# A change to a kernel

A Trainium2 kernel in Tile. Each change is traced through the code before it is run; then its result is given, and at the end why.

## The inputs

From the reference program:

~~~python
D_MODEL = 1024
BATCH = 1
SEQ = 256
DEPTH = 2
GRID_W = 64
CTX_LEN = 256
N_MIXERS = 2
N_LRU_LAYERS = (DEPTH + N_MIXERS - 1) // N_MIXERS
N_ATTN_LAYERS = DEPTH // N_MIXERS
D_RNN = D_MODEL
N_LRU_BLOCKS = 8
LRU_BLOCK = D_RNN // N_LRU_BLOCKS
CONV_W = 4
LRU_C = 8.0
HEAD_DIM = 64
N_HEADS = D_MODEL // HEAD_DIM
N_KV_HEADS = 4
KV_GROUP = N_HEADS // N_KV_HEADS
ROPE_THETA = 10000.0
Q_BLOCK = 128
N_EXPERTS = 16
N_EXPERT_GROUPS = 4
EXPERTS_PER_GROUP = N_EXPERTS // N_EXPERT_GROUPS
TOP_K = 2
EXPERT_FF = 512
N_MOD = 6
EPS = 1e-6
kernel_name = "hybrid_rglru_gqa_grouped_moe_dit"
~~~

The reference program's inputs, by name, type and shape:

~~~text
x: float32 [1, 256, 1024]
c: float32 [1, 1024]
ctx: float32 [1, 256, 1024]
c_ctx: float32 [1024]
ada_w: float32 [2, 1024, 6144]
ada_b: float32 [2, 6144]
norm_mix_w: float32 [2, 1024]
norm_ffn_w: float32 [2, 1024]
lru_in_w: float32 [1, 1024, 2048]
lru_conv_w: float32 [1, 4, 1024]
lru_conv_b: float32 [1, 1024]
lru_gate_a_w: float32 [1, 2, 8, 128, 128]
lru_gate_a_b: float32 [1, 2, 1024]
lru_gate_x_w: float32 [1, 2, 8, 128, 128]
lru_gate_x_b: float32 [1, 2, 1024]
lru_lambda: float32 [1, 2, 1024]
lru_out_w: float32 [1, 1024, 1024]
attn_qkv_w: float32 [1, 1024, 1536]
attn_q_norm_w: float32 [1, 64]
attn_k_norm_w: float32 [1, 64]
attn_o_w: float32 [1, 1024, 1024]
router_w: float32 [1024, 16]
router_b: float32 [16]
moe_w1: float32 [2, 16, 1024, 512]
moe_w3: float32 [2, 16, 1024, 512]
moe_w2: float32 [2, 16, 512, 1024]
~~~

## The kernel

This version passes the check below. Parts that the changes do not touch are left out, as marked.

~~~python
from contextlib import ExitStack
import concourse.bass as bass
import concourse.tile as tile
from concourse import mybir
from concourse._compat import with_exitstack
F32 = mybir.dt.float32
BF16 = mybir.dt.bfloat16
I32 = mybir.dt.int32
AF = mybir.ActivationFunctionType
ALU = mybir.AluOpType
AX = mybir.AxisListType
ET = mybir.EngineType
D = 1024
NK = 8
E = 16
FF = 512
EPS = 1e-6
NW = 6
FAR = 8192
C_ID, C_LT, C_IO, C_D2, C_D4 = 0, 128, 256, 384, 512
C_COS, C_SIN = 640, 768
C_LM = 896
C_P = 912
C_J = 913
C_CG = 916
C_N = 980
@with_exitstack
def hybrid_kernel(ctx: ExitStack, tc: tile.TileContext, x, c, ctxt, c_ctx, ada_w, ada_b, norm_mix_w, norm_ffn_w,
                  lru_in_w, lru_conv_w, lru_conv_b, lru_gate_a_w, lru_gate_a_b, lru_gate_x_w, lru_gate_x_b,
                  lru_lambda, lru_out_w, attn_qkv_w, attn_q_norm_w, attn_k_norm_w, attn_o_w,
                  router_w, router_b, moe_w1, moe_w3, moe_w2, cf, out, dbg=None):
    nc = tc.nc
    PSUM = bass.MemoryType.PSUM
    cp = ctx.enter_context(tc.tile_pool(name="const", bufs=1))
    wp = ctx.enter_context(tc.tile_pool(name="weights", bufs=NW))
    ps = ctx.enter_context(tc.tile_pool(name="psum", bufs=8, space=PSUM))
    dp = ctx.enter_context(tc.tile_pool(name="dram", bufs=1, space=bass.MemoryType.DRAM))
    def bank(name="bank"):
        return ps.tile([128, 512], F32, tag="bank", name=name)
    def show(name, ap):
        if dbg is not None and name in dbg:
            nc.gpsimd.dma_start(dbg[name], ap)
    jobs = []
    live = {}
    state = {"sent": 0}
    def kview(w, n0, n1):
        return w[:, n0:n1].rearrange("(k p) f -> p k f", p=128)
    def add_job(key, parts):
        jobs.append((key, parts))
    def send():
        if state["sent"] >= len(jobs):
            return
        key, parts = jobs[state["sent"]]
        state["sent"] += 1
        t = wp.tile([128, 4096], F32, tag="w", name="w")
        for lo, hi, src in parts:
            dst = t[:, lo:hi]
            nd = len(src.shape)
            if nd == 3:
                dst = dst.rearrange("p (a b) -> p a b", a=src.shape[1])
            nc.sync.dma_start(dst, src)
        live[key] = t
    def take(key):
        return live[key]
    def done(key):
        live.pop(key)
        send()
    def ada_job(i, n):
        add_job(("ada", i, n), [(0, 4096, kview(ada_w[i], n * 512, n * 512 + 512))])
    for n in range(4):
        ada_job(0, n)
    iw = lru_in_w[0]
    for h in range(2):
# ... lines 74 to 79 left out
            ])
        for n in range(4):
            ada_job(0, 4 + 4 * h + n)
    for n in range(4):
        ada_job(1, n)
    for h in range(2):
        add_job(("out", h), [(0, 4096, lru_out_w[0][h * 512:(h + 1) * 512].rearrange("(k p) f -> p k f", p=128))])
    for n in range(4, 12):
        ada_job(1, n)
    def moe_jobs(i):
        for e in range(E):
            add_job(("w1", i, e), [(0, 4096, kview(moe_w1[i][e], 0, FF))])
            add_job(("w3", i, e), [(0, 4096, kview(moe_w3[i][e], 0, FF))])
            add_job(("w2", i, e), [(0, 4096, moe_w2[i][e].rearrange("(k p) f -> p k f", p=128))])
    moe_jobs(0)
    for n in (2, 0, 1):
        add_job(("qkv", n), [(0, 4096, kview(attn_qkv_w[0], n * 512, n * 512 + 512))])
    for h in range(2):
        add_job(("o", h), [(0, 4096, attn_o_w[0][h * 512:(h + 1) * 512].rearrange("(k p) f -> p k f", p=128))])
    moe_jobs(1)
    cst = cp.tile([128, C_N], F32, name="cst")
    nc.scalar.dma_start(cst, cf)
    ident = cst[:, C_ID:C_ID + 128]
    crow = cp.tile([16, 128], F32, name="crow")
    nc.scalar.dma_start(crow[0:8, :], c_ctx.rearrange("(k p) -> k p", p=128))
    nc.scalar.dma_start(crow[8:16, :], c[0].rearrange("(k p) -> k p", p=128))
    xr = cp.tile([128, 4, D], F32, name="xr")
    nc.scalar.dma_start(xr[:, 0:2, :], ctxt[0].rearrange("(a p) d -> p a d", p=128))
    nc.scalar.dma_start(xr[:, 2:4, :], x[0].rearrange("(a p) d -> p a d", p=128))
    for _ in range(NW):
        send()
    v1 = cp.tile([128, 128], F32, name="v1")
    v2 = cp.tile([128, 128], F32, name="v2")
    nc.gpsimd.memset(v2, 0.0)
    def rows(t, at, src):
        n = src.shape[0]
        nc.scalar.dma_start(t[at:at + n, :], src)
# ... lines 117 to 124 left out
    rw = cp.tile([128, NK, E], F32, name="rw")
    nc.scalar.dma_start(rw, router_w.rearrange("(k p) e -> p k e", p=128))
    rb = cp.tile([128, E], F32, name="rb")
    nc.scalar.dma_start(rb, router_b.unsqueeze(0).to_broadcast([128, E]))
    qkw = cp.tile([128, 2, 64], F32, name="qkw")
    nc.scalar.dma_start(qkw[:, 0, :], attn_q_norm_w.to_broadcast([128, 64]))
    nc.scalar.dma_start(qkw[:, 1, :], attn_k_norm_w.to_broadcast([128, 64]))
    eps = cp.tile([128, 1], F32, name="eps")
    nc.vector.memset(eps, EPS)
    pt = bank()
    nc.tensor.transpose(pt[:, 0:16], crow, ident[0:16, 0:16])
    st = cp.tile([128, NK, 32], F32, name="st")
# ... lines 137 to 142 left out
    vt = cp.tile([128, 256], F32, name="vt")
# ... lines 144 to 147 left out
    lt_b = cp.tile([128, 128], BF16, name="lt_b")
    nc.vector.tensor_copy(lt_b, cst[:, C_LT:C_LT + 128])
    io_b = cp.tile([128, 128], BF16, name="io_b")
    nc.vector.tensor_copy(io_b, cst[:, C_IO:C_IO + 128])
    dup_b = cp.tile([128, 256], BF16, name="dup_b")
    nc.vector.tensor_copy(dup_b, cst[:, C_D2:C_D2 + 256])
    ones_b = cp.tile([128, 128], BF16, name="ones_b")
    nc.vector.memset(ones_b, 1.0)
    adT = [cp.tile([128, 48, 2], F32, name=f"adT{i}") for i in range(2)]
    adx = ctx.enter_context(tc.tile_pool(name="adx", bufs=2))
    def ada(i, n):
        w = take(("ada", i, n)).rearrange("p (k f) -> p k f", k=NK)
        pa = bank()
        for r in range(2):
            for g in range(4):
                nc.tensor.matmul(pa[32 * g:32 * g + 32, :], st[:, 4 * r + g, :], w[:, 4 * r + g, :],
                                 start=r == 0, stop=r == 1, skip_group_check=True, tile_position=(0, 32 * g))
        done(("ada", i, n))
        ra = adx.tile([128, 512], F32, tag="ra", name="ra")
        nc.scalar.activation(ra, pa, AF.Copy)
        pb = bank()
        for q in range(4):
            nc.tensor.transpose(pb[:, q * 128:(q + 1) * 128], ra[:, q * 128:(q + 1) * 128], ident)
        rs = adx.tile([128, 4, 2], F32, tag="rs", name="rs")
        nc.vector.tensor_reduce(rs, pb.rearrange("p (q g j) -> p q j g", q=4, g=4)[:, :, 0:2, :], AX.X, ALU.add)
        nc.vector.tensor_add(adT[i][:, 4 * n:4 * n + 4, :], rs,
                             adab[:, i * 48 + 4 * n:i * 48 + 4 * n + 4].unsqueeze(2).to_broadcast([128, 4, 2]))
    SH_M, SC_M, G_M, SH_F, SC_F, G_F = range(6)
    def vec(i, m):
        return adT[i][:, m * 8:m * 8 + 8, :]
    def scale_vec(i, m, gain0, name):
        t = cp.tile([128, NK, 2], F32, name=name)
        g = vt[:, gain0 + i * 8:gain0 + i * 8 + 8].unsqueeze(2).to_broadcast([128, NK, 2])
        nc.vector.scalar_tensor_tensor(t, vec(i, m), 1.0, g, ALU.add, ALU.mult)
        return t
    def spread(dst, v, j):
        for h in range(2):
            pb = bank()
            for k in range(4):
                nc.tensor.matmul(pb[:, k * 128:(k + 1) * 128], v[:, 4 * h + k, j:j + 1].to_broadcast([128, 128]),
                                 ident, start=True, stop=True)
            nc.scalar.activation(dst[:, h * 512:(h + 1) * 512], pb, AF.Copy)
    def rstds(pool, srcs, junk):
        n = len(srcs)
        ss = pool.tile([128, 4], F32, tag="ss", name="ss")
        for a, s in enumerate(srcs):
            nc.scalar.activation(junk, s, AF.Square, accum_out=ss[:, a:a + 1])
        nc.scalar.activation(ss[:, 0:n], ss[:, 0:n], AF.Sqrt, bias=eps, scale=1.0 / D)
        rr = pool.tile([128, 4], F32, tag="rr", name="rr")
        nc.vector.reciprocal(rr[:, 0:n], ss[:, 0:n])
        return rr
    def mixer_in(pool, i, hT):
        junk = pool.tile([128, D], F32, tag="junk", name="junk", bufs=1)
        rr = rstds(pool, [xr[:, a, :] for a in range(4)], junk)
        A = scale_vec(i, SC_M, 96, f"am{i}")
        B = vec(i, SH_M)
        for j in range(2):
            xn = pool.tile([128, 2, D], F32, tag="xn", name="xn")
            for a in range(2):
                nc.vector.tensor_scalar(xn[:, a, :], xr[:, 2 * j + a, :], rr[:, 2 * j + a:2 * j + a + 1], None, ALU.mult)
            for k in range(NK):
                pb = bank()
                for a in range(2):
                    nc.tensor.transpose(pb[:, a * 128:(a + 1) * 128], xn[:, a, k * 128:(k + 1) * 128], ident)
                dst = hT[:, k, j * 256:(j + 1) * 256]
                if k % 2:
                    nc.scalar.activation(dst, pb[:, 0:256], AF.Identity, bias=B[:, k, j:j + 1], scale=A[:, k, j:j + 1])
                else:
                    nc.vector.tensor_scalar(dst, pb[:, 0:256], A[:, k, j:j + 1], B[:, k, j:j + 1], ALU.mult, ALU.add)
    def residual(pool, i, m, chunk, pbs, gb):
        for h in range(2):
            sl = slice(h * 512, h * 512 + 512)
            t = pool.tile([128, 512], F32, tag="rt", name="rt")
            nc.vector.tensor_mul(t, pbs[h], gb[chunk // 2][:, sl])
            nc.vector.tensor_add(xr[:, chunk, sl], xr[:, chunk, sl], t)
    for n in range(4):
        ada(0, n)
    k8 = cp.tile([128, 16], F32, name="k8")
    k8n = cp.tile([128, 16], F32, name="k8n")
    k4 = cp.tile([128, 16], F32, name="k4")
    sw = cp.tile([128, 4, 16], F32, name="sw")
    def lambda_terms():
        nl, w, s, s2 = (sw[:, a, :] for a in range(4))
# ... lines 231 to 248 left out
    with tc.tile_pool(name="big0", bufs=1) as bp:
        hT = bp.tile([128, NK, 512], F32, name="hT")
        yT = bp.tile([128, NK, 512], F32, name="yT")
        with tc.tile_pool(name="n0", bufs=2) as n0:
            mixer_in(n0, 0, hT)
        show("hT0", hT)
        with tc.tile_pool(name="m0", bufs=1) as mp:
            upad = [mp.tile([128, 2, 260], F32, name=f"upad{a}") for a in range(2)]
            for a in range(2):
                nc.gpsimd.memset(upad[a], 0.0)
            def front(b):
                w = take(("in", b // 4)).rearrange("p (k f) -> p k f", k=NK)
                cs = slice((b % 4) * 128, (b % 4) * 128 + 128)
                pu = bank()
                for k in range(NK):
                    nc.tensor.matmul(pu, w[:, k, cs], hT[:, k, :], start=k == 0, stop=k == NK - 1)
                if b % 4 == 3:
                    done(("in", b // 4))
                up = upad[b % 2]
                nc.scalar.activation(up[:, :, 2:258], pu.rearrange("p (s t) -> p s t", s=2), AF.Copy)
                uc = mp.tile([128, 512], F32, tag="uc", name="uc", bufs=2)
                ucv = uc.rearrange("p (s t) -> p s t", s=2)
                nc.vector.tensor_scalar(ucv, up[:, :, 0:256], convw[:, b:b + 1], convb[:, b:b + 1], ALU.mult, ALU.add)
                for k in range(1, 4):
                    nc.vector.scalar_tensor_tensor(ucv, up[:, :, k:k + 256], convw[:, k * 8 + b:k * 8 + b + 1], ucv,
                                                   ALU.mult, ALU.add)
                return uc
            def gate_mm(b, uc):
                g = take("gates").rearrange("p (m d n e) -> p m d n e", m=2, d=2, n=8)
                r = {}
                for m in range(2):
                    for d in range(2):
                        pg = bank()
                        nc.tensor.matmul(pg, g[:, m, d, b, :], uc, start=True, stop=True)
                        t = mp.tile([128, 512], F32, tag=f"g{m}{d}", name=f"g{m}{d}")
                        bias = (gab, gxb)[m][:, d * 8 + b:d * 8 + b + 1]
                        nc.scalar.activation(t, pg, AF.Sigmoid, bias=bias)
                        r[m, d] = t
                if b == 7:
                    done("gates")
                return r
            def back(b, uc, r, pg):
                e = {}
                for d in range(2):
                    col = d * 8 + b
                    e[d] = mp.tile([128, 512], F32, tag=f"e{d}", name=f"e{d}")
                    nc.scalar.activation(e[d], r[0, d], AF.Exp, scale=k8n[:, col:col + 1])
                    nc.scalar.activation(r[0, d], r[0, d], AF.Tanh, scale=k4[:, col:col + 1])
                gl = mp.tile([128, 512], F32, tag="gl", name="gl")
                nc.scalar.activation(gl, pg, AF.Gelu_apprx_tanh)
                for d in range(2):
                    nc.scalar.activation(r[0, d], r[0, d], AF.Sqrt)
                hs = {}
                for d in range(2):
                    nc.vector.tensor_mul(r[1, d], r[1, d], uc)
                    nc.vector.scalar_tensor_tensor(r[0, d], e[d], 1.0, r[0, d], ALU.add, ALU.mult)
                    nc.vector.tensor_mul(r[1, d], r[1, d], r[0, d])
                    h = mp.tile([128, 512], F32, tag=f"h{d}", name=f"h{d}")
                    if d == 0:
                        nc.vector.tensor_tensor_scan(h, e[d], r[1, d], 0.0, ALU.mult, ALU.add)
                    else:
                        nc.vector.tensor_tensor_scan(h[:, 255::-1], e[d][:, 255::-1], r[1, d][:, 255::-1], 0.0,
                                                     ALU.mult, ALU.add)
                        nc.vector.tensor_tensor_scan(h[:, 511:255:-1], e[d][:, 511:255:-1], r[1, d][:, 511:255:-1],
                                                     h[:, 0:1], ALU.mult, ALU.add)
                    hs[d] = h
                nc.vector.tensor_add(hs[0], hs[0], hs[1])
                nc.vector.tensor_mul(yT[:, b, :], hs[0], gl)
            def gelu_mm(b):
                w = take(("ing", b // 4)).rearrange("p (k f) -> p k f", k=NK)
                cs = slice((b % 4) * 128, (b % 4) * 128 + 128)
                pg = bank()
                for k in range(NK):
                    nc.tensor.matmul(pg, w[:, k, cs], hT[:, k, :], start=k == 0, stop=k == NK - 1)
                if b % 4 == 3:
                    done(("ing", b // 4))
                return pg
            uc = front(0)
            for b in range(8):
                pg = gelu_mm(b)
                r = gate_mm(b, uc)
                nxt = front(b + 1) if b < 7 else None
                back(b, uc, r, pg)
                uc = nxt
                if b == 3:
                    for n in range(4, 8):
                        ada(0, n)
            for n in range(8, 12):
                ada(0, n)
        show("yT0", yT)
        with tc.tile_pool(name="o0", bufs=2) as op:
            gb = [op.tile([128, D], F32, name=f"gm{j}", bufs=1) for j in range(2)]
            for j in range(2):
                spread(gb[j], vec(0, G_M), j)
            for n in range(4):
                ada(1, n)
            for a in range(4):
                pbs = [bank(), bank()]
                for k in range(NK):
                    w = take(("out", k // 4)).rearrange("p (k f) -> p k f", k=4)
                    for h in range(2):
                        nc.tensor.matmul(pbs[h], yT[:, k, a * 128:(a + 1) * 128], w[:, k % 4, h * 512:(h + 1) * 512],
                                         start=k == 0, stop=k == NK - 1)
                residual(op, 0, G_M, a, pbs, gb)
            done(("out", 0))
            done(("out", 1))
    show("xr0", xr)
    def moe(i, chunks, filler):
        C = len(chunks)
        T = 128 * C
        conds = sorted({a // 2 for a in chunks})
        hr = dp.tile([T, D], F32, name=f"hr{i}")
        yr = dp.tile([2 * T, D], F32, name=f"yr{i}")
        rp = ctx2.enter_context(tc.tile_pool(name=f"route{i}", bufs=1))
        A = scale_vec(i, SC_F, 112, f"af{i}")
        lg = rp.tile([128, C, E], F32, name="lg")
        with tc.tile_pool(name=f"r{i}", bufs=2) as q:
            ab, bb = {}, {}
            for j in conds:
                ab[j] = q.tile([128, D], F32, name=f"ab{j}", bufs=1)
                bb[j] = q.tile([128, D], F32, name=f"bb{j}", bufs=1)
                spread(ab[j], A, j)
                spread(bb[j], vec(i, SH_F), j)
            junk = q.tile([128, D], F32, tag="junk", name="junk", bufs=1)
            rr = rstds(q, [xr[:, a, :] for a in chunks], junk)
            for n, a in enumerate(chunks):
                j = a // 2
                h = q.tile([128, D], F32, tag="h", name="h")
                nc.vector.scalar_tensor_tensor(h, xr[:, a, :], rr[:, n:n + 1], ab[j], ALU.mult, ALU.mult)
                nc.vector.tensor_add(h, h, bb[j])
                nc.scalar.dma_start(hr[n * 128:(n + 1) * 128, :], h)
                hT = q.tile([128, D], F32, tag="hT", name="hT")
# ... lines 381 to 394 left out
            def small(shape, name, dt=F32):
                return q.tile(shape, dt, name=name, bufs=1)
# ... lines 397 to 428 left out
            gk = ranks(gs, C, "k2")
            nc.vector.tensor_scalar(gk, gk, 0.5, None, ALU.is_lt)
            nc.vector.tensor_mul(m.rearrange("p (n i) -> p n i", i=4), m.rearrange("p (n i) -> p n i", i=4),
                                 gk.unsqueeze(2).to_broadcast([128, G4, 4]))
            mb = small([128, C * E], "mb", BF16)
            nc.vector.tensor_copy(mb, m)
            pp = bank()
            for n in range(C):
                nc.tensor.matmul(pp[:, n * E:(n + 1) * E], lt_b, mb[:, n * E:(n + 1) * E], start=True, stop=n == 0)
                for n2 in range(n):
                    nc.tensor.matmul(pp[:, n * E:(n + 1) * E], ones_b, mb[:, n2 * E:(n2 + 1) * E], start=False,
                                     stop=n2 == n - 1)
            pcn = bank()
            for n in range(C):
                nc.tensor.matmul(pcn[:, 0:E], ones_b, mb[:, n * E:(n + 1) * E], start=n == 0, stop=n == C - 1)
            cn = rp.tile([128, E], I32, name="cn")
            nc.vector.tensor_copy(cn, pcn[:, 0:E])
            show(f"cn{i}", cn)
            ps1 = rp.tile([128, C * E], F32, name="ps1")
            nc.vector.scalar_tensor_tensor(ps1, pp[:, 0:C * E], 1.0, m, ALU.add, ALU.mult)
            nc.vector.tensor_mul(pm, pf, m)
            nc.vector.tensor_reduce(mx, pm.rearrange("p (c e) -> p c e", c=C), AX.X, ALU.add)
            nc.vector.reciprocal(mx, mx)
            gate = small([128, C, E], "gate")
            nc.vector.tensor_mul(gate, pm.rearrange("p (c e) -> p c e", c=C), mx.unsqueeze(2).to_broadcast([128, C, E]))
            V = rp.tile([128, C, E, 6], BF16, name="V")
            cg = cst[:, C_CG:C_CG + C * E].rearrange("p (c e) -> p c e", c=C)
            nc.vector.tensor_copy(V[:, :, :, 0], cst[:, C_P:C_P + 1].unsqueeze(2).to_broadcast([128, C, E]))
            nc.vector.tensor_copy(V[:, :, :, 1], cg)
            nc.vector.scalar_tensor_tensor(V[:, :, :, 2], rk.rearrange("p (c e) -> p c e", c=C), float(C), cg,
                                           ALU.mult, ALU.add)
            for s in range(3):
                nc.vector.tensor_copy(V[:, :, :, 3 + s], gate)
                if s < 2:
                    nc.vector.tensor_sub(gate, gate, V[:, :, :, 3 + s])
        ps1v = ps1.rearrange("p (c e) -> p c e", c=C)
        wk = ctx2.enter_context(tc.tile_pool(name=f"moe{i}", bufs=2))
        def lists(e0, ne, b, pool, tag):
            pr = bank()
            for e in range(e0, e0 + ne):
                for n in range(C):
                    oh = wk.tile([128, 128], BF16, tag="oh", name="oh", bufs=4)
                    if b == 0:
                        nc.vector.tensor_scalar(oh, io_b, ps1v[:, n, e:e + 1], None, ALU.is_equal)
                    else:
                        nc.vector.tensor_scalar(oh, io_b, 128.0 * b, ps1v[:, n, e:e + 1], ALU.add, ALU.is_equal)
                    nc.tensor.matmul(pr[:, (e - e0) * 6:(e - e0) * 6 + 6], oh, V[:, n, e, :], start=n == 0, stop=n == C - 1)
            w = ne * 6
            r1 = wk.tile([128, w], BF16, tag=f"r1{tag}", name="r1")
            nc.vector.tensor_copy(r1, pr[:, 0:w])
            p2 = bank()
            for v in range(2):
                nc.tensor.matmul(p2[:, v * w:(v + 1) * w], dup_b[:, v * 128:(v + 1) * 128], r1, start=True, stop=True)
            r = wk.tile([128, 3, ne, 6], F32, tag=f"r{tag}", name="r")
            nc.vector.tensor_copy(r[:, 0].rearrange("p e c -> p (e c)"), r1)
            nc.vector.tensor_copy(r[:, 1:3].rearrange("p v e c -> p (v e c)"), p2[:, 0:2 * w])
            gi = pool.tile([128, ne], I32, tag=f"gi{tag}", name="gi")
            f = wk.tile([128, 3, ne], F32, tag=f"f{tag}", name="f")
            nc.vector.scalar_tensor_tensor(f[:, 0], r[:, 0, :, 1], 128.0, r[:, 0, :, 0], ALU.mult, ALU.add)
            nc.vector.tensor_scalar(gi, f[:, 0], float(FAR), None, ALU.add)
            yi = pool.tile([128, 3, ne], I32, tag=f"yi{tag}", name="yi")
            nc.vector.scalar_tensor_tensor(f, r[:, :, :, 2], 128.0, r[:, :, :, 0], ALU.mult, ALU.add)
            for v in range(3):
                nc.vector.tensor_scalar(yi[:, v], f[:, v], float(1 << v), cst[:, C_J + v:C_J + v + 1], ALU.mult, ALU.add)
            gt = pool.tile([128, 3, ne], F32, tag=f"gt{tag}", name="gt")
            nc.vector.tensor_add(gt, r[:, :, :, 5], r[:, :, :, 4])
            nc.vector.tensor_add(gt, gt, r[:, :, :, 3])
            return gi, yi, gt
        NX = 3
        xg = [wk.tile([128, D], F32, name=f"xg{a}", bufs=1) for a in range(NX + 1)]
        for a in range(NX + 1):
            nc.gpsimd.memset(xg[a], 0.0)
        def gather(dst, idx):
            nc.gpsimd.indirect_dma_start(out=dst, out_offset=None, in_=hr[:, :],
                                         in_offset=bass.IndirectOffsetOnAxis(ap=idx, axis=0),
                                         bounds_check=T - 1, oob_is_err=False)
        def turn(src, tag):
            hT = wk.tile([128, NK, 128], F32, tag=tag, name="hTe")
            for s in range(2):
                pb = bank()
                for k in range(4):
                    kk = 4 * s + k
                    nc.tensor.transpose(pb[:, k * 128:(k + 1) * 128], src[:, kk * 128:(kk + 1) * 128], ident)
                dst = hT[:, 4 * s:4 * s + 4, :].rearrange("p k t -> p (k t)")
                if s == 0:
                    nc.vector.tensor_copy(dst, pb)
                else:
                    nc.scalar.activation(dst, pb, AF.Copy)
            return hT
        def block(v, hT, W1, W3, W2, gt, yi):
            G = 1 << v
            Tn = 128 // G
            fg = FF // G
            nq = 4 // G
            p1, p3 = bank(), bank()
            for pw, W in ((p1, W1), (p3, W3)):
                for k in range(NK):
                    for g in range(G):
                        nc.tensor.matmul(pw[g * Tn:(g + 1) * Tn, 0:fg], hT[:, k, 0:Tn], W[:, k, g * fg:(g + 1) * fg],
                                         start=k == 0, stop=k == NK - 1, skip_group_check=True)
            s = wk.tile([128, FF], F32, tag="s", name="s")
            nc.scalar.activation(s[:, 0:fg], p1[:, 0:fg], AF.Silu)
            nc.vector.tensor_mul(s[:, 0:fg], s[:, 0:fg], p3[:, 0:fg])
            pa = bank()
            for q in range(nq):
                nc.tensor.transpose(pa[:, q * 128:(q + 1) * 128], s[:, q * 128:(q + 1) * 128], ident)
            aT = wk.tile([128, 512], F32, tag="aT", name="aT")
            nc.vector.tensor_copy(aT[:, 0:fg], pa[:, 0:fg])
            y = wk.tile([128, D], F32, tag="y", name="y")
            dg = D // G
            for h in range(2 if G == 1 else 1):
                py = bank()
                wd = min(dg, 512)
                for f in range(4):
                    g, q = divmod(f, nq)
                    for j in range(G):
                        nc.tensor.matmul(py[j * Tn:(j + 1) * Tn, 0:wd], aT[:, q * 128 + g * Tn:q * 128 + (g + 1) * Tn],
                                         W2[:, f, j * dg + h * 512:j * dg + h * 512 + wd],
                                         start=f == 0, stop=f == 3, skip_group_check=True)
                nc.scalar.activation(y[:, h * 512:h * 512 + wd], py[:, 0:wd], AF.Copy, scale=gt)
            nc.gpsimd.indirect_dma_start(out=yr[:, :].rearrange("r (g f) -> (r g) f", g=G),
                                         out_offset=bass.IndirectOffsetOnAxis(ap=yi, axis=0),
                                         in_=y[:, 0:dg], in_offset=None, bounds_check=2 * T * G - 1, oob_is_err=False)
        def pick(n, base, vs, hT, Ws, gt, yi, e):
            if len(vs) == 1:
                block(vs[0], hT, *Ws, gt[:, vs[0], e:e + 1], yi[:, vs[0], e:e + 1])
                return
            v = vs[0]
            with tc.If(n > base + (64 >> v)) as cmp:
                block(v, hT, *Ws, gt[:, v, e:e + 1], yi[:, v, e:e + 1])
            with cmp.Else():
                pick(n, base, vs[1:], hT, Ws, gt, yi, e)
        NG = 4
        info = {}
        for g in range(1):
            info[g] = lists(g * NG, NG, 0, rp, f"g{g}")
        for e in range(2):
            gather(xg[e % NX], info[e // NG][0][:, e % NG:e % NG + 1])
        hTs = {0: turn(xg[0], "hTe")}
        engines = [ET.PE, ET.Activation, ET.DVE, ET.Pool]
        for e in range(E):
            gi, yi, gt = info[e // NG]
            el = e % NG
            if e + 2 < E:
                if (e + 2) // NG not in info:
                    info[(e + 2) // NG] = lists((e + 2) // NG * NG, NG, 0, rp, f"g{(e + 2) // NG}")
                gather(xg[(e + 2) % NX], info[(e + 2) // NG][0][:, (e + 2) % NG:(e + 2) % NG + 1])
            if e + 1 < E:
                hTs[e + 1] = turn(xg[(e + 1) % NX], "hTe")
            Ws = [take((w, i, e)).rearrange("p (k f) -> p k f", k=n) for w, n in (("w1", 8), ("w3", 8), ("w2", 4))]
            n = nc.values_load(cn[0:1, e:e + 1], engines=engines, min_val=0, max_val=T)
            with tc.If(n > 0):
                pick(n, 0, [0, 1, 2], hTs.pop(e), Ws, gt, yi, el)
                def more(b):
                    with tc.If(n > 128 * b):
                        gi2, yi2, gt2 = lists(e, 1, b, wk, "x")
                        gather(xg[NX], gi2[:, 0:1])
                        hT2 = turn(xg[NX], "hTx")
                        pick(n, 128 * b, [0, 1, 2] if b == 1 else [0], hT2, Ws, gt2, yi2, 0)
                        if b + 1 < C:
                            more(b + 1)
                more(1)
            for w in ("w1", "w3", "w2"):
                done((w, i, e))
        with tc.tile_pool(name=f"fin{i}", bufs=2) as q:
            gf = {}
            for j in conds:
                gf[j] = q.tile([128, D], F32, name=f"gf{j}", bufs=1)
                spread(gf[j], vec(i, G_F), j)
            for n, a in enumerate(chunks):
                yy = q.tile([128, 2, D], F32, tag="yy", name="yy")
# ... lines 600 to 604 left out
                if i == 1:
                    nc.sync.dma_start(out[0, n * 128:(n + 1) * 128, :], xr[:, a, :])
    with ExitStack() as ctx2:
        moe(0, [0, 1, 2, 3], lambda: [ada(1, n) for n in range(4, 12)])
    show("xr1", xr)
    with tc.tile_pool(name="big1", bufs=1) as bp:
        kT = bp.tile([128, 4, 512], F32, name="kT")
        vv = bp.tile([128, 4, 256], F32, name="vv")
        qT = bp.tile([128, 8, 256], F32, name="qT")
        oT = bp.tile([128, 8, 256], F32, name="oT")
        with tc.tile_pool(name="a1", bufs=2) as ap:
            hT = ap.tile([128, NK, 512], F32, name="hT1", bufs=1)
            with tc.tile_pool(name="n1", bufs=1) as n1:
                mixer_in(n1, 1, hT)
            rope = ap.tile([128, 2, 2, 2, 64], F32, name="rope", bufs=1)
            for m in range(2):
                for n in range(2):
                    cos = cst[:, C_COS + n * 64:C_COS + n * 64 + 64]
# ... lines 623 to 628 left out
            def project(key, chunk_list):
                w = take(key).rearrange("p (k f) -> p k f", k=NK)
                res = []
                for a in chunk_list:
                    pb = bank()
                    for k in range(NK):
                        nc.tensor.matmul(pb, hT[:, k, a * 128:(a + 1) * 128], w[:, k, :], start=k == 0, stop=k == NK - 1)
                    res.append(pb)
                done(key)
                return res
            def head_rstd(pbs, nh):
                n = len(pbs)
                ss = ap.tile([128, n, nh], F32, tag=f"hs{nh}", name="hss", bufs=1)
                for a, pb in enumerate(pbs):
                    sq = ap.tile([128, 512], F32, tag="sq", name="sq")
                    nc.scalar.activation(sq[:, 0:nh * 64], pb[:, 0:nh * 64], AF.Square)
                    nc.vector.tensor_reduce(ss[:, a, :], sq[:, 0:nh * 64].rearrange("p (h f) -> p h f", f=64), AX.X, ALU.add)
                nc.scalar.activation(ss, ss, AF.Sqrt, bias=eps, scale=1.0 / 64)
                nc.vector.reciprocal(ss, ss)
                return ss
            def rotate(dst, qn, m, n, nh):
                co = rope[:, m, n, 0, :].unsqueeze(1).to_broadcast([128, nh, 64])
                nc.vector.tensor_mul(dst, qn, co)
                dv = qn.rearrange("p h (a t f) -> p h a t f", a=2, t=2)
                sv = rope[:, m, n, 1, :].rearrange("p (a t f) -> p a t f", a=2, t=2)
                tmp = ap.tile([128, 512], F32, tag="rtmp", name="rtmp")
                tv = tmp[:, 0:nh * 64].rearrange("p (h a t f) -> p h a t f", a=2, t=2, f=16)
                for t in range(2):
                    for a2 in range(2):
                        nc.vector.tensor_mul(tv[:, :, a2, t, :], dv[:, :, a2, 1 - t, :],
                                             sv[:, a2, t, :].unsqueeze(1).to_broadcast([128, nh, 16]))
                nc.vector.tensor_add(dst, dst, tmp[:, 0:nh * 64].rearrange("p (h f) -> p h f", f=64))
            kvs = project(("qkv", 2), range(4))
            rs = head_rstd(kvs, 4)
            for a in range(4):
                nc.scalar.activation(vv[:, a, :], kvs[a][:, 256:512], AF.Copy)
                kn = ap.tile([128, 4, 64], F32, tag="kn", name="kn")
                nc.vector.tensor_mul(kn, kvs[a][:, 0:256].rearrange("p (h f) -> p h f", f=64),
                                     rs[:, a, :].unsqueeze(2).to_broadcast([128, 4, 64]))
                kd = ap.tile([128, 4, 2, 64], F32, tag="kd", name="kd")
                if a < 2:
                    nc.vector.tensor_mul(kd[:, :, 0, :], kn, qkw[:, 1, :].unsqueeze(1).to_broadcast([128, 4, 64]))
                else:
                    rotate(kd[:, :, 0, :], kn, 1, a - 2, 4)
                nc.vector.tensor_copy(kd[:, :, 1, :], kd[:, :, 0, :])
                pb = bank()
                for h in range(4):
                    nc.tensor.transpose(pb[:, h * 128:(h + 1) * 128], kd[:, h, :, :].rearrange("p b f -> p (b f)"), ident)
                nc.scalar.activation(kT[:, :, a * 128:(a + 1) * 128], pb.rearrange("p (h t) -> p h t", h=4), AF.Copy)
            show("kT", kT)
            for half in range(2):
                qs = project(("qkv", half), (2, 3))
                rs = head_rstd(qs, 8)
                for n in range(2):
                    qn = ap.tile([128, 8, 64], F32, tag="qn", name="qn")
                    nc.vector.tensor_mul(qn, qs[n].rearrange("p (h f) -> p h f", f=64),
                                         rs[:, n, :].unsqueeze(2).to_broadcast([128, 8, 64]))
                    qq = ap.tile([128, 8, 64], F32, tag="qq", name="qq")
                    rotate(qq, qn, 0, n, 8)
                    pb = bank()
                    for h in range(4):
                        nc.tensor.transpose(pb[:, h * 128:(h + 1) * 128],
                                            qq[:, 2 * h:2 * h + 2, :].rearrange("p b f -> p (b f)"), ident)
                    nc.scalar.activation(qT[:, half * 4:half * 4 + 4, n * 128:(n + 1) * 128],
                                         pb.rearrange("p (h t) -> p h t", h=4), AF.Copy)
            show("qT", qT)
        with tc.tile_pool(name="a2", bufs=2) as ap:
            for pr in range(8):
                kv = pr // 2
                pT = {}
                for u in range(2):
                    lo = 64 * u
                    pt_ = ap.tile([128, 4, 256], F32, tag=f"pT{u}", name="pT")
                    for n in range(2):
                        sb = bank()
                        nc.tensor.matmul(sb, qT[lo:lo + 64, pr, n * 128:(n + 1) * 128], kT[lo:lo + 64, kv, :],
                                         start=True, stop=True)
                        mx = ap.tile([128, 2], F32, tag="mx", name="mx")
                        nc.vector.tensor_reduce(mx[:, 0:1], sb, AX.X, ALU.max)
                        nc.vector.tensor_scalar(mx[:, 0:1], mx[:, 0:1], -0.125, None, ALU.mult)
                        pe = ap.tile([128, 512], F32, tag="pe", name="pe")
                        nc.scalar.activation(pe, sb, AF.Exp, bias=mx[:, 0:1], scale=0.125, accum_out=mx[:, 1:2])
                        nc.vector.reciprocal(mx[:, 1:2], mx[:, 1:2])
                        nc.vector.tensor_scalar(pe, pe, mx[:, 1:2], None, ALU.mult)
                        tb = bank()
                        for s in range(4):
                            nc.tensor.transpose(tb[:, s * 128:(s + 1) * 128], pe[:, s * 128:(s + 1) * 128], ident)
                        nc.vector.tensor_copy(pt_[:, :, n * 128:(n + 1) * 128], tb.rearrange("p (s t) -> p s t", s=4))
                    pT[u] = pt_
                ob = bank()
                for s in range(4):
                    for u in range(2):
                        nc.tensor.matmul(ob[64 * u:64 * u + 64, 0:256], vv[:, s, kv * 64:kv * 64 + 64], pT[u][:, s, :],
                                         start=s == 0, stop=s == 3, skip_group_check=True)
                nc.scalar.activation(oT[:, pr, :], ob[:, 0:256], AF.Copy)
            show("oT", oT)
            gb = [None, ap.tile([128, D], F32, name="gm_1", bufs=1)]
            spread(gb[1], vec(1, G_M), 1)
            for n in range(2):
                pbs = [bank(), bank()]
                for k in range(NK):
                    w = take(("o", k // 4)).rearrange("p (k f) -> p k f", k=4)
                    for h in range(2):
                        nc.tensor.matmul(pbs[h], oT[:, k, n * 128:(n + 1) * 128], w[:, k % 4, h * 512:(h + 1) * 512],
                                         start=k == 0, stop=k == NK - 1)
                residual(ap, 1, G_M, 2 + n, pbs, gb)
            done(("o", 0))
            done(("o", 1))
    show("xr2", xr)
    with ExitStack() as ctx2:
        moe(1, [2, 3], lambda: None)
def _constants():
    import numpy as np
    a = np.zeros((128, C_N), np.float32)
    i = np.arange(128)
    a[:, C_ID:C_ID + 128] = np.eye(128)
    a[:, C_LT:C_LT + 128] = i[:, None] < i[None, :]
    a[:, C_IO:C_IO + 128] = i + 1
    a[:, C_D2:C_D2 + 128] = i[:, None] == i[None, :] % 64
    a[:, C_D4:C_D4 + 128] = i[:, None] == i[None, :] % 32
    half = np.float32(16)
    inv = np.float32(10000.0) ** (-np.arange(16, dtype=np.float32) / half)
    t = np.arange(256)
    for ax, pos in enumerate((t // 64, t % 64)):
        ang = pos.astype(np.float32)[:, None] * inv
        for n in range(2):
            co, si = np.cos(ang[n * 128:n * 128 + 128]), np.sin(ang[n * 128:n * 128 + 128])
            at = C_COS + n * 64 + ax * 32
            a[:, at:at + 16] = co
            a[:, at + 16:at + 32] = co
            at = C_SIN + n * 64 + ax * 32
            a[:, at:at + 16] = -si
            a[:, at + 16:at + 32] = si
    e = np.arange(4)
    a[:, C_LM:C_LM + 16] = (e[None, :] < e[:, None]).reshape(-1)
    a[:, C_P] = i
    for v in range(3):
        a[:, C_J + v] = FAR * (1 << v) + i // (128 >> v)
    a[:, C_CG:C_CG + 64] = np.repeat(np.arange(4) - FAR // 128, 16)
    return a
_INS = ['x', 'c', 'ctx', 'c_ctx', 'ada_w', 'ada_b', 'norm_mix_w', 'norm_ffn_w', 'lru_in_w', 'lru_conv_w', 'lru_conv_b',
        'lru_gate_a_w', 'lru_gate_a_b', 'lru_gate_x_w', 'lru_gate_x_b', 'lru_lambda', 'lru_out_w', 'attn_qkv_w',
        'attn_q_norm_w', 'attn_k_norm_w', 'attn_o_w', 'router_w', 'router_b', 'moe_w1', 'moe_w3', 'moe_w2']
_OUTS = [((1, 256, 1024), 'float32')]
def kernel(**inputs):
# ... lines 774 to 780 left out
    for name in _INS + ['consts']:
        a = _constants() if name == 'consts' else _np.ascontiguousarray(inputs[name])
        arrays[f"in_{name}_dram"] = a
        args.append(nc.dram_tensor(f"in_{name}_dram", a.shape, _mybir.dt.from_np(a.dtype), kind="ExternalInput").ap())
    for i, (shape, dtype) in enumerate(_OUTS):
        dt = _mybir.dt.from_np(_np.dtype(dtype))
        args.append(nc.dram_tensor(f"out_{i}_dram", shape, dt, kind="ExternalOutput").ap())
# ... lines 788 to 793 left out
~~~

## The check

Each version is built for the chip and then run in the instruction-level simulator with its race detector on. The run must end, and the outputs must be finite and agree with the reference within bounds. A version can fail by a data race, a semaphore race, a deadlock, NaN or inf, wrong values, a read of memory that it has not written, or a refusal by the build. The simulator fills memory that was never written with NaN and refuses most reads of bytes that still belong to an earlier tile. Tile gives a tile its slot at its first write; tiles of one tag take their slots in the order in which the code first writes them, while other ready work may be reordered; a deadlock over slots is found when the kernel is built.

## Change 1, to the kernel above

~~~diff
--- before.py
+++ after.py
@@ -15,7 +15,7 @@
 E = 16
 FF = 512
 EPS = 1e-6
-NW = 6
+NW = 7
 FAR = 8192
 C_ID, C_LT, C_IO, C_D2, C_D4 = 0, 128, 256, 384, 512
 C_COS, C_SIN = 640, 768
@@ -80,11 +80,9 @@
             ])
         for n in range(4):
             ada_job(0, 4 + 4 * h + n)
-    for n in range(4):
-        ada_job(1, n)
     for h in range(2):
         add_job(("out", h), [(0, 4096, lru_out_w[0][h * 512:(h + 1) * 512].rearrange("(k p) f -> p k f", p=128))])
-    for n in range(4, 12):
+    for n in range(4):
         ada_job(1, n)
     def moe_jobs(i):
         for e in range(E):
@@ -92,10 +90,14 @@
             add_job(("w3", i, e), [(0, 4096, kview(moe_w3[i][e], 0, FF))])
             add_job(("w2", i, e), [(0, 4096, moe_w2[i][e].rearrange("(k p) f -> p k f", p=128))])
     moe_jobs(0)
+    for n in range(4, 10):
+        ada_job(1, n)
     for n in (2, 0, 1):
         add_job(("qkv", n), [(0, 4096, kview(attn_qkv_w[0], n * 512, n * 512 + 512))])
     for h in range(2):
         add_job(("o", h), [(0, 4096, attn_o_w[0][h * 512:(h + 1) * 512].rearrange("(k p) f -> p k f", p=128))])
+    for n in range(10, 12):
+        ada_job(1, n)
     moe_jobs(1)
     cst = cp.tile([128, C_N], F32, name="cst")
     nc.scalar.dma_start(cst, cf)
@@ -328,20 +330,17 @@
                 pg = gelu_mm(b)
                 r = gate_mm(b, uc)
                 nxt = front(b + 1) if b < 7 else None
+                if b < 6:
+                    ada(0, 4 + b)
                 back(b, uc, r, pg)
                 uc = nxt
-                if b == 3:
-                    for n in range(4, 8):
-                        ada(0, n)
-            for n in range(8, 12):
+            for n in range(10, 12):
                 ada(0, n)
         show("yT0", yT)
         with tc.tile_pool(name="o0", bufs=2) as op:
             gb = [op.tile([128, D], F32, name=f"gm{j}", bufs=1) for j in range(2)]
             for j in range(2):
                 spread(gb[j], vec(0, G_M), j)
-            for n in range(4):
-                ada(1, n)
             for a in range(4):
                 pbs = [bank(), bank()]
                 for k in range(NK):
@@ -462,7 +461,8 @@
                 if s < 2:
                     nc.vector.tensor_sub(gate, gate, V[:, :, :, 3 + s])
         ps1v = ps1.rearrange("p (c e) -> p c e", c=C)
-        wk = ctx2.enter_context(tc.tile_pool(name=f"moe{i}", bufs=2))
+        work = ExitStack()
+        wk = work.enter_context(tc.tile_pool(name=f"moe{i}", bufs=2))
         def lists(e0, ne, b, pool, tag):
             pr = bank()
             for e in range(e0, e0 + ne):
@@ -515,20 +515,23 @@
                 else:
                     nc.scalar.activation(dst, pb, AF.Copy)
             return hT
-        def block(v, hT, W1, W3, W2, gt, yi):
+        def up(v, hT, W1, W3, s):
             G = 1 << v
             Tn = 128 // G
             fg = FF // G
-            nq = 4 // G
             p1, p3 = bank(), bank()
             for pw, W in ((p1, W1), (p3, W3)):
                 for k in range(NK):
                     for g in range(G):
                         nc.tensor.matmul(pw[g * Tn:(g + 1) * Tn, 0:fg], hT[:, k, 0:Tn], W[:, k, g * fg:(g + 1) * fg],
                                          start=k == 0, stop=k == NK - 1, skip_group_check=True)
-            s = wk.tile([128, FF], F32, tag="s", name="s")
             nc.scalar.activation(s[:, 0:fg], p1[:, 0:fg], AF.Silu)
             nc.vector.tensor_mul(s[:, 0:fg], s[:, 0:fg], p3[:, 0:fg])
+        def down(v, s, W2, gt, yi):
+            G = 1 << v
+            Tn = 128 // G
+            fg = FF // G
+            nq = 4 // G
             pa = bank()
             for q in range(nq):
                 nc.tensor.transpose(pa[:, q * 128:(q + 1) * 128], s[:, q * 128:(q + 1) * 128], ident)
@@ -549,15 +552,14 @@
             nc.gpsimd.indirect_dma_start(out=yr[:, :].rearrange("r (g f) -> (r g) f", g=G),
                                          out_offset=bass.IndirectOffsetOnAxis(ap=yi, axis=0),
                                          in_=y[:, 0:dg], in_offset=None, bounds_check=2 * T * G - 1, oob_is_err=False)
-        def pick(n, base, vs, hT, Ws, gt, yi, e):
+        def pick(n, base, vs, fn):
             if len(vs) == 1:
-                block(vs[0], hT, *Ws, gt[:, vs[0], e:e + 1], yi[:, vs[0], e:e + 1])
+                fn(vs[0])
                 return
-            v = vs[0]
-            with tc.If(n > base + (64 >> v)) as cmp:
-                block(v, hT, *Ws, gt[:, v, e:e + 1], yi[:, v, e:e + 1])
+            with tc.If(n > base + (64 >> vs[0])) as cmp:
+                fn(vs[0])
             with cmp.Else():
-                pick(n, base, vs[1:], hT, Ws, gt, yi, e)
+                pick(n, base, vs[1:], fn)
         NG = 4
         info = {}
         for g in range(1):
@@ -573,23 +575,32 @@
                 if (e + 2) // NG not in info:
                     info[(e + 2) // NG] = lists((e + 2) // NG * NG, NG, 0, rp, f"g{(e + 2) // NG}")
                 gather(xg[(e + 2) % NX], info[(e + 2) // NG][0][:, (e + 2) % NG:(e + 2) % NG + 1])
+            W1, W3, W2 = [take((w, i, e)).rearrange("p (k f) -> p k f", k=n) for w, n in (("w1", 8), ("w3", 8), ("w2", 4))]
+            n = nc.values_load(cn[0:1, e:e + 1], engines=engines, min_val=0, max_val=T)
+            hT = hTs.pop(e)
+            s = wk.tile([128, FF], F32, tag="s", name="s")
+            with tc.If(n > 0):
+                pick(n, 0, [0, 1, 2], lambda v: up(v, hT, W1, W3, s))
             if e + 1 < E:
                 hTs[e + 1] = turn(xg[(e + 1) % NX], "hTe")
-            Ws = [take((w, i, e)).rearrange("p (k f) -> p k f", k=n) for w, n in (("w1", 8), ("w3", 8), ("w2", 4))]
-            n = nc.values_load(cn[0:1, e:e + 1], engines=engines, min_val=0, max_val=T)
             with tc.If(n > 0):
-                pick(n, 0, [0, 1, 2], hTs.pop(e), Ws, gt, yi, el)
+                pick(n, 0, [0, 1, 2], lambda v: down(v, s, W2, gt[:, v, el:el + 1], yi[:, v, el:el + 1]))
                 def more(b):
                     with tc.If(n > 128 * b):
                         gi2, yi2, gt2 = lists(e, 1, b, wk, "x")
                         gather(xg[NX], gi2[:, 0:1])
                         hT2 = turn(xg[NX], "hTx")
-                        pick(n, 128 * b, [0, 1, 2] if b == 1 else [0], hT2, Ws, gt2, yi2, 0)
+                        def both(v):
+                            s2 = wk.tile([128, FF], F32, tag="s2", name="s2")
+                            up(v, hT2, W1, W3, s2)
+                            down(v, s2, W2, gt2[:, v, 0:1], yi2[:, v, 0:1])
+                        pick(n, 128 * b, [0, 1, 2] if b == 1 else [0], both)
                         if b + 1 < C:
                             more(b + 1)
                 more(1)
             for w in ("w1", "w3", "w2"):
                 done((w, i, e))
+        work.close()
         with tc.tile_pool(name=f"fin{i}", bufs=2) as q:
             gf = {}
             for j in conds:
@@ -605,17 +616,20 @@
                 if i == 1:
                     nc.sync.dma_start(out[0, n * 128:(n + 1) * 128, :], xr[:, a, :])
     with ExitStack() as ctx2:
-        moe(0, [0, 1, 2, 3], lambda: [ada(1, n) for n in range(4, 12)])
+        moe(0, [0, 1, 2, 3], lambda: [ada(1, n) for n in range(4)])
+    for n in range(4, 10):
+        ada(1, n)
     show("xr1", xr)
     with tc.tile_pool(name="big1", bufs=1) as bp:
         kT = bp.tile([128, 4, 512], F32, name="kT")
         vv = bp.tile([128, 4, 256], F32, name="vv")
         qT = bp.tile([128, 8, 256], F32, name="qT")
-        oT = bp.tile([128, 8, 256], F32, name="oT")
-        with tc.tile_pool(name="a1", bufs=2) as ap:
-            hT = ap.tile([128, NK, 512], F32, name="hT1", bufs=1)
-            with tc.tile_pool(name="n1", bufs=1) as n1:
+        with ExitStack() as actx:
+            hp = actx.enter_context(tc.tile_pool(name="h1", bufs=1))
+            hT = hp.tile([128, NK, 512], F32, name="hT1")
+            with tc.tile_pool(name="n1", bufs=2) as n1:
                 mixer_in(n1, 1, hT)
+            ap = actx.enter_context(tc.tile_pool(name="a1", bufs=2))
             rope = ap.tile([128, 2, 2, 2, 64], F32, name="rope", bufs=1)
             for m in range(2):
                 for n in range(2):
@@ -693,34 +707,49 @@
                                          pb.rearrange("p (h t) -> p h t", h=4), AF.Copy)
             show("qT", qT)
         with tc.tile_pool(name="a2", bufs=2) as ap:
-            for pr in range(8):
+            oT = ap.tile([128, 8, 256], F32, name="oT", bufs=1)
+            pT, pes = {}, {}
+            def score(pr, u, n):
+                lo = 64 * u
+                sb = bank()
+                nc.tensor.matmul(sb, qT[lo:lo + 64, pr, n * 128:(n + 1) * 128], kT[lo:lo + 64, pr // 2, :],
+                                 start=True, stop=True)
+                mx = ap.tile([128, 2], F32, tag="mx", name="mx", bufs=4)
+                nc.vector.tensor_reduce(mx[:, 0:1], sb, AX.X, ALU.max)
+                nc.vector.tensor_scalar(mx[:, 0:1], mx[:, 0:1], -0.125, None, ALU.mult)
+                pe = ap.tile([128, 512], F32, tag="pe", name="pe", bufs=4)
+                nc.scalar.activation(pe, sb, AF.Exp, bias=mx[:, 0:1], scale=0.125, accum_out=mx[:, 1:2])
+                nc.vector.reciprocal(mx[:, 1:2], mx[:, 1:2])
+                nc.vector.tensor_scalar(pe, pe, mx[:, 1:2], None, ALU.mult)
+                pes[pr, u, n] = pe
+            def flip(pr, u, n):
+                if n == 0:
+                    pT[pr, u] = ap.tile([128, 4, 256], F32, tag=f"pT{u}", name="pT")
+                pe = pes.pop((pr, u, n))
+                tb = bank()
+                for s in range(4):
+                    nc.tensor.transpose(tb[:, s * 128:(s + 1) * 128], pe[:, s * 128:(s + 1) * 128], ident)
+                dst = pT[pr, u][:, :, n * 128:(n + 1) * 128]
+                if n == 0:
+                    nc.vector.tensor_copy(dst, tb.rearrange("p (s t) -> p s t", s=4))
+                else:
+                    nc.scalar.activation(dst, tb.rearrange("p (s t) -> p s t", s=4), AF.Copy)
+            def weigh(pr):
                 kv = pr // 2
-                pT = {}
-                for u in range(2):
-                    lo = 64 * u
-                    pt_ = ap.tile([128, 4, 256], F32, tag=f"pT{u}", name="pT")
-                    for n in range(2):
-                        sb = bank()
-                        nc.tensor.matmul(sb, qT[lo:lo + 64, pr, n * 128:(n + 1) * 128], kT[lo:lo + 64, kv, :],
-                                         start=True, stop=True)
-                        mx = ap.tile([128, 2], F32, tag="mx", name="mx")
-                        nc.vector.tensor_reduce(mx[:, 0:1], sb, AX.X, ALU.max)
-                        nc.vector.tensor_scalar(mx[:, 0:1], mx[:, 0:1], -0.125, None, ALU.mult)
-                        pe = ap.tile([128, 512], F32, tag="pe", name="pe")
-                        nc.scalar.activation(pe, sb, AF.Exp, bias=mx[:, 0:1], scale=0.125, accum_out=mx[:, 1:2])
-                        nc.vector.reciprocal(mx[:, 1:2], mx[:, 1:2])
-                        nc.vector.tensor_scalar(pe, pe, mx[:, 1:2], None, ALU.mult)
-                        tb = bank()
-                        for s in range(4):
-                            nc.tensor.transpose(tb[:, s * 128:(s + 1) * 128], pe[:, s * 128:(s + 1) * 128], ident)
-                        nc.vector.tensor_copy(pt_[:, :, n * 128:(n + 1) * 128], tb.rearrange("p (s t) -> p s t", s=4))
-                    pT[u] = pt_
                 ob = bank()
                 for s in range(4):
                     for u in range(2):
-                        nc.tensor.matmul(ob[64 * u:64 * u + 64, 0:256], vv[:, s, kv * 64:kv * 64 + 64], pT[u][:, s, :],
+                        nc.tensor.matmul(ob[64 * u:64 * u + 64, 0:256], vv[:, s, kv * 64:kv * 64 + 64], pT[pr, u][:, s, :],
                                          start=s == 0, stop=s == 3, skip_group_check=True)
                 nc.scalar.activation(oT[:, pr, :], ob[:, 0:256], AF.Copy)
+            combos = [(pr, u, n) for pr in range(8) for u in range(2) for n in range(2)]
+            for t in range(len(combos) + 5):
+                if t < len(combos):
+                    score(*combos[t])
+                if 0 <= t - 3 < len(combos):
+                    flip(*combos[t - 3])
+                if t >= 8 and (t - 4) % 4 == 0:
+                    weigh((t - 8) // 4)
             show("oT", oT)
             gb = [None, ap.tile([128, D], F32, name="gm_1", bufs=1)]
             spread(gb[1], vec(1, G_M), 1)
@@ -736,7 +765,7 @@
             done(("o", 1))
     show("xr2", xr)
     with ExitStack() as ctx2:
-        moe(1, [2, 3], lambda: None)
+        moe(1, [2, 3], lambda: [ada(1, n) for n in range(10, 12)])
 def _constants():
     import numpy as np
     a = np.zeros((128, C_N), np.float32)
~~~

### Trace

1. The hunks, in order.
- `NW` 6 to 7: one more 16384-byte slot of tag `w`, one more initial `send()`.
- Job list: `out` 0 and 1, `ada(1,0..3)`, moe 0, `ada(1,4..9)`, qkv, o, `ada(1,10..11)`, moe 1.
- LRU loop: `ada(0,4+b)` for b<6, 10 and 11 after the loop; `ada(1,0..3)` leaves `o0`. Touches tags `w`, `bank`, `ra`, `rs` and `adT`.
- `wk` moves to its own stack, closed before `fin`.
- `block` splits into `up` and `down`; `pick` takes a callback.
- Expert loop: `s` is created outside the `If`; `turn` sits between two `If(n > 0)` blocks; new tag `s2`.
- New fillers; `ada(1,4..9)` after moe 0; new pool `h1`, `n1` at bufs=2, `a1` opened after `n1`.
- Attention is pipelined: `oT` in `a2`, `mx` and `pe` at bufs=4, half of the `pT` copies on ScalarE.

2. Is every `take` key live? The lines that add `in`, `ing` and `gates` are left out. In the passing version `gate_mm(0)` runs with only jobs 4 to 9 live, so `in`0, `ing`0 and `gates` precede `ada(0,4)`. That gives jobs 4-6 for those, 7-10 for ada 4..7, 11-12 for the h=1 pair, 13-16 for ada 8..11, 17-18 for `out`.
- After ada 0..3, 11 jobs are sent.
- b=0 and b=1: ada 4 and 5 send jobs 11 and 12, both ahead of `front(4)` at b=3.
- b=2: `in`0 and ada 6 send ada 8 and 9. b=3: `ing`0 and ada 7 send ada 10 and 11.
- b=4 and b=5 take ada 8 and 9 and send both `out` jobs.
- b=6 and b=7: `in`1, `ing`1 and `gates` send `ada(1,0..2)`.
- ada 10, 11 and the two `out` releases send `ada(1,3)` and expert 0's three weights.
- After expert 15, `ada(1,4..9)` and qkv 2 are live. Six releases send qkv 0, qkv 1, o 0, o 1 and `ada(1,10..11)`.

No key is missing. Each send follows a `done` placed after that tile's last reader, so seven slots cover seven live tiles.

3. Are `adT` columns written before they are read? `ada(i,n)` writes columns 4n..4n+3 and `vec(i,m)` reads 8m..8m+7, which is n=2m and 2m+1. Layer 0 is complete before `spread(gb[j], vec(0, G_M), j)`. For layer 1, `mixer_in` needs n=0..3, written by moe 0's filler. `G_M`, `SH_F` and `SC_F` need n=4..9, written before `big1`. `G_F` needs n=10 and 11 and is read only in `fin`. The `filler()` call is in left-out lines. The only omitted stretch after that read is the inside of the final chunk loop, and the passing version needed the same jobs cleared before the expert weights, so the call precedes the read.

4. PSUM in the LRU loop. `pg` stays live until `nc.scalar.activation(gl, pg, AF.Gelu_apprx_tanh)`. Before that come four gate banks, `pu`, and now `pa` and `pb`. That is 1+4+1+2 = 8 tiles for 8 slots, even if none were released early, so no slot cycle forms.

5. SBUF per partition. The Trainium skill, "SBUF — State Buffer", gives about 208 KiB usable, or 212992 bytes. The resident part is weights 114688, printed constants about 27776 and `adx` 4160, together 146624.
- `big0`+`m0`: 32768+4160+4096+8192+4096+2048+4096 = 59456, total 206080.
- moe 0: `wk` large tags 1024+16384+8192+8192+4096+4096+4096+8192 = 54272, small tags about 4100, `route` about 2000, total about 207000. `fin` (24576) opens only after `work.close()`.
- `big1`+`h1`+`n1`: 20480+16384+20608, total 204096.
- `big1`+`h1`+`a1`: 20480+16384+24576+128, total 208192.
- `big1`+`a2`: 20480+8192+128+8192+16384+4096+4096, total 208192.

The peak leaves about 4600 bytes for tiles in omitted lines. The passing version's same phase summed to 98304+31936+28672+41088+12352 = 212352, which exceeds the new peak by 4160.

6. Does `down` read only what `up` wrote? Both picks test the same `n` with base 0, so they choose the same v.
- v=0: `up` writes `s[:, 0:512]` and `down` transposes four 128-column blocks.
- v=1: 256 columns written, nq=2 blocks read.
- v=2: 128 columns written, one block read.

All 128 partitions of `p1` are written, as G groups of Tn. At n=0 neither block runs. `s` has two slots and each tile's last read is in its own trip. The callbacks run inside `pick` during the same trip, so `s`, `hT` and `el` are current. A tile created outside an `If` and first written in alternative branches is new in this kernel; on how the builder places its slot the Trainium skill does not say, so this remains a risk and not a finding.

7. The moved `turn`. At e=0 the gather fills `xg[2]`, `up` reads `hTs[0]`, and `turn` reads `xg[1]`, filled before the loop. At e=7 the gather fills `xg[0]`, last read by the `turn` at e=5, and `turn` reads `xg[2]`, filled at e=6. At e=15 neither runs. The last reader of `hT` for expert e now precedes the next `hTe` write, which lowers the demand on the two slots. `s2` is created, written and read inside one branch of `both`.

8. Pool order. `wk` opens after `route` and closes before it. `gi`, `yi` and `gt` of the main path live in `rp`. The printed `fin` lines use nothing of `wk`. `a1` opens after `n1` has closed and is closed before `h1`, so the nesting is last in, first out.

9. Attention pipeline, t = 0..36.
- `weigh` fires at t=8, 12, ..., 36, giving pr=0..7.
- `weigh(0)` needs flips 0..3, done at t=3..6. `weigh(3)` at t=20 needs flips 12..15, done at t=15..18. `weigh(7)` needs flips 28..31, done at t=31..34.
- `pe`: at `score(t)` tiles t-3..t are live, four for bufs=4; tile t-4 was flipped at t-1.
- `pT0` for pr is written at t=4pr+3 and read at 4pr+8; the third tile arrives at 4pr+11. `pT1` is written at 4pr+5 and its third arrives at 4pr+13. Two slots suffice for each.
- Both column halves are written, n=0 by VectorE and n=1 by ScalarE, each reading its own bank `tb`.

The Trainium skill, "PSUM — Partial Sum Buffer", allows ScalarE reads of PSUM and forbids different row tiles writing one bank at once. The score matmuls at `lo`=0 and 64 each take `sb = bank()`, so those in flight together hold different banks. All eight `oT[:, pr, :]` are written before the output projection reads them.

10. Weighing. No printed line produces a missing key, an early read, a slot cycle or an overflow. The possible faults rank as follows: first a build refusal, over the branch-written `s` or the thin SBUF margin; then a stale read of `s` across the two blocks. The riskiest new access is the transpose of `s` in `down`, closed by `pick(n, 0, [0, 1, 2], lambda v: up(v, hT, W1, W3, s))` under the identical condition. The forecast is that the version passes.

Verdict before the run: it passes the check (chance of passing: 67 in 100).

### Result

The version passed the check.

## Why change 1 passed

A near version deadlocked:

~~~text
DeadlockException: Deadlock detected!
Tile s_1873 (needed by I-1822, BassTileConditionalBlock from kernel.py::589) is waiting for a slot of tag 's' (without tag= or offset=, a tile's tag is its name) of pool 'moe0' (bufs=2); only 1 of that tag's slots is held (by s_1610), but this control-flow block can't start until as many are free as its body uses.
If the tiles on a line above must be live at the same time, raise bufs= for their tag or give some of them another tag.
  line 817, in kernel: with _tile.TileContext(nc) as tc:
~~~

From that version to this one:

~~~diff
--- before.py
+++ after.py
@@ -592,5 +592,5 @@
                         hT2 = turn(xg[NX], "hTx")
                         def both(v):
-                            s2 = wk.tile([128, FF], F32, tag="s", name="s")
+                            s2 = wk.tile([128, FF], F32, tag="s2", name="s2")
                             up(v, hT2, W1, W3, s2)
                             down(v, s2, W2, gt2[:, v, 0:1], yi2[:, v, 0:1])
~~~

The tightest place is the second `with tc.If(n > 0):` block of the expert loop. The tile `s` is created outside it, written by `up` in the first block and read by `down` in the second, so it holds one of the two slots of tag `s` in `wk` (bufs=2) when the second block starts. The overflow path `more` is nested in that same block, and its `both` needs another [128, 512] tile.

The deciding rule comes from the near version's message: a control-flow block may be unable to start when fewer slots of a tag are free than its body uses. There `both` allocated with `tag="s"`. One slot was held by s_1610, likely the outer `s`, and s_1873 waited for a slot, needed by the block at line 589, which is `with tc.If(n > 128 * b):` in `more`, where only `both` creates tiles of that tag: the body's demand on tag `s` exceeded the one free slot. The deadlock was found while building, so no program resulted.

The line `s2 = wk.tile([128, FF], F32, tag="s2", name="s2")` prevents this. The second block then asks for no new slot of `s`, and both slots of `s2` are free at its entry, since no `s2` tile lives outside `both`. In the original `block`, `s` was likewise created and consumed inside one branch, with nothing of that tag held from outside.

On a chip. No chip run of this version is shown, and a pass in the simulator leaves that open.

The trace in hindsight. Steps 6 and 7 carried the forecast, but step 7 only notes that `s2` lives inside one branch; it never asks why the tag must differ from `s`, the line that decides the case.



The result settles step 6's doubt about the branch-written `s` and the SBUF margin, for the build and the simulator. Step 2 inferred the order of the `in`, `ing` and `gates` jobs, and step 3 the place of `filler()`, from left-out lines.

To carry over. When a change makes a tile live across a `tc.If` block, check every tile created inside that block, nested branches included, for the same tag: if the slots held from outside plus those the body uses do not fit in `bufs`, a block may be unable to start, and raising `bufs` or giving the inner tile its own tag avoids that.
